# A change to a kernel

A Trainium2 kernel in Tile. Each change is traced through the code before it is run; then its result is given, and at the end why.

## The inputs

From the reference program:

~~~python
D_MODEL = 1024
BATCH = 1
SEQ = 1024
DEPTH = 1
ML_WIDTH = D_MODEL
ML_HEADS = 4
ML_HEAD_DIM = ML_WIDTH // ML_HEADS
ML_CHUNK = 128
CONV_WIDTH = 5
DA_WIDTH = D_MODEL
DA_HEADS = 8
DA_V_DIM = DA_WIDTH // DA_HEADS
DA_QK_DIM = DA_V_DIM // 2
Q_BLOCK = 128
ROPE_THETA = 10000.0
NORM_EPS = 1e-6
SEG_SIZES = (ML_WIDTH,) * 5 + (4 * ML_HEADS,) + (DA_WIDTH,) * 4 + (D_MODEL,) * 2
PROJ_WIDTH = sum(SEG_SIZES)
kernel_name = "hybrid_mlstm_diffattn_gated_block"
_drawn_inputs = setup_inputs
def setup_inputs(seed: int = 0) -> dict:
    key = jax.random.key(seed)
    ks = jax.random.split(key, 14)
    f32 = jnp.float32
    x = jax.random.normal(ks[0], (BATCH, SEQ, D_MODEL), f32)
    positions = (jnp.arange(SEQ, dtype=jnp.int32)[None, :]
                 + jax.random.randint(ks[1], (BATCH, 1), 0, 1024, dtype=jnp.int32))
    norm_g = 1.0 + 0.02 * jax.random.normal(ks[2], (DEPTH, D_MODEL), f32)
    w_in = jax.random.normal(ks[3], (DEPTH, D_MODEL, PROJ_WIDTH), f32) * D_MODEL ** -0.5
    zeros_h = jnp.zeros((ML_HEADS,), f32)
    f_off = jnp.linspace(3.0, 6.0, ML_HEADS, dtype=f32)
    gate_offsets = jnp.stack([zeros_h, f_off, zeros_h, f_off])
    ml_gate_b = 0.1 * jax.random.normal(ks[4], (DEPTH, 4, ML_HEADS), f32) + gate_offsets[None]
    ml_conv_w = jax.random.normal(ks[5], (DEPTH, CONV_WIDTH, 2 * ML_WIDTH), f32) * CONV_WIDTH ** -0.5
    ml_norm_g = 1.0 + 0.02 * jax.random.normal(ks[6], (DEPTH, ML_HEADS, ML_HEAD_DIM), f32)
    da_lambda = 0.1 * jax.random.normal(ks[7], (DEPTH, 4, DA_QK_DIM), f32)
    da_subln_g = 1.0 + 0.02 * jax.random.normal(ks[8], (DEPTH, DA_V_DIM), f32)
    gate_b = 0.02 * jax.random.normal(ks[9], (DEPTH, 2, D_MODEL), f32)
    w_branch_a = jax.random.normal(ks[10], (DEPTH, ML_WIDTH, D_MODEL), f32) * ML_WIDTH ** -0.5
    w_branch_b = jax.random.normal(ks[11], (DEPTH, DA_WIDTH, D_MODEL), f32) * DA_WIDTH ** -0.5
    w_out = jax.random.normal(ks[12], (DEPTH, D_MODEL, D_MODEL), f32) * D_MODEL ** -0.5
    final_g = 1.0 + 0.02 * jax.random.normal(ks[13], (D_MODEL,), f32)
    return {"x": x, "positions": positions, "norm_g": norm_g, "w_in": w_in,
            "ml_gate_b": ml_gate_b, "ml_conv_w": ml_conv_w, "ml_norm_g": ml_norm_g,
            "da_lambda": da_lambda, "da_subln_g": da_subln_g, "gate_b": gate_b,
            "w_branch_a": w_branch_a, "w_branch_b": w_branch_b, "w_out": w_out,
            "final_g": final_g}
def setup_inputs(seed=0):
    import zlib
    import numpy as np
    out = dict(_drawn_inputs(seed))
    spreads = {}
    factors = {'norm_g': 4.497, 'ml_norm_g': 8.0, 'da_subln_g': 8.0, 'gate_b': 8.0, 'final_g': 2.741}
    for name, (base, spread) in spreads.items():
        noise = np.random.default_rng([zlib.crc32(name.encode()), seed]).standard_normal(out[name].shape)
        drawn = base * np.exp(spread * noise) if base else spread * noise
        out[name] = __import__('jax').numpy.asarray(drawn.astype(out[name].dtype))
    for name, factor in factors.items():
        out[name] = (out[name] * factor).astype(out[name].dtype)
    return out
~~~

## The kernel

This version passes the check below. Parts that the changes do not touch are left out, as marked.

~~~python
import numpy as np
import concourse.bass as bass
import concourse.tile as tile
from concourse import mybir
from concourse.masks import make_identity
F32 = mybir.dt.float32
F32R = mybir.dt.float32r
I32 = mybir.dt.int32
AF = mybir.ActivationFunctionType
ALU = mybir.AluOpType
AX = mybir.AxisListType
S = 1024
D = 1024
EPS = 1e-6
NH_A, DH = 4, 256
# ... lines 16 to 18 left out
NB = L // 128
LAMBDA_INIT = 0.8 - 0.6 * float(np.exp(-0.0))
OFF = dict(aq=0, ak=1024, av=2048, ao=3072, az=4096, ag=5120, bq=5136, bk=6160, bv=7184, bz=8208, ga=9232, gb=10256)
# ... lines 22 to 36 left out
class Unit:
    __slots__ = ("cost", "fn", "keys", "tag", "hold", "name", "after", "lane")
    def __init__(self, cost, fn, keys=(), tag=None, hold=0.0, name=None, after=(), lane=0):
        self.cost, self.fn, self.keys = cost, fn, keys
        self.tag, self.hold, self.name, self.after, self.lane = tag, hold, name, after, lane
# ... lines 42 to 46 left out
class Weaver:
    def __init__(self):
        self.now, self.free, self.ends, self.banks, self.out, self.coming = 0.0, {}, {}, {}, [], set()
    def ready(self, u, taken=0):
        t = 0.0
        if isinstance(u, Chain):
            c, used = 0.0, {}
            for x in u.parts:
                t = max(t, self.ready(x, used.get(x.tag, 0)) - c)
                c += x.cost
                used[x.tag] = used.get(x.tag, 0) + 1
            return t
        for n, d in u.after:
            t = max(t, self.ends.get(n, INF if n in self.coming else 0.0) + d)
        if u.tag:
            held = sorted(self.free.get(u.tag, []))
            n = self.banks.get(u.tag, 1) - taken
# ... lines 64 to 66 left out
    def put(self, u):
# ... lines 68 to 73 left out
        if u.tag:
            self.free[u.tag] = (self.free.get(u.tag, []) + [self.now + u.hold])[-8:]
        if u.name:
            self.ends[u.name] = self.now
        self.out.append(u)
    def add(self, *units):
        for u in units:
            self.put(u)
    def weave(self, *lists):
        lanes = {}
        for i, un in enumerate(lists):
            total, c = sum(u.cost for u in un) or 1.0, 0.0
            for u in un:
                lanes.setdefault((i, u.lane), []).append((c / total, u))
# ... lines 88 to 96 left out
class Block:
    def __init__(self, tc, A):
# ... lines 99 to 102 left out
        self.raws = {}
        self.late = False
        self.ml, self.opening, self.ahead, self.terms, self.forms = False, True, False, {}, 0
        self.rs, self.tk, self.loaded = {}, {}, set()
        for n in ("w1", "w2", "wy", "wr"):
            setattr(self, n, _Late(self, "_" + n))
# ... lines 109 to 113 left out
    def tr(self, out, in_):
        k = in_.shape[0]
        self.t.transpose(out, in_, self.ident[0:k, 0:k])
    def rsqrt(self, pool, ssq, scale, bias, name, bufs=1, eng=None):
        v = eng or self.v
        shp = list(ssq.shape)
        t = lambda n: pool.tile(shp, F32, name=f"{name}_{n}", tag=f"rsq{n}{shp[1]}", bufs=bufs)
# ... lines 121 to 135 left out
    def col_src(self, key):
        kind = key[0]
        if kind == "w_in":
            return self.A["w_in"][0][:, key[1]:key[1] + 128]
        return self.A[kind][0][:, key[1]:key[1] + 128]
    def load_raw(self, key):
        if key in self.raws:
            return self.raws[key]
        raw = self.wpool.tile([128, 8, 128], F32, name="raw", tag="raw")
        if key[0] == "ag":
            src = self.A["w_in"][0][:, OFF["ag"]:OFF["ag"] + 16]
            self.q.dma_start(out=raw[:, :, 0:16], in_=src.rearrange("(k p) e -> p k e", p=128))
        elif key[0] in ("av", "bv"):
            o = OFF[key[0]] + 256 * key[1]
            src = self.A["w_in"][0][512 * key[2]:512 * key[2] + 512, o:o + 256]
            self.q.dma_start(out=wide(raw), in_=src.rearrange("(k p) e -> p k e", p=128))
        else:
            self.q.dma_start(out=raw, in_=self.col_src(key).rearrange("(k p) e -> p k e", p=128))
        self.raws[key] = raw
        return raw
    def load_w(self, key, nxt=None):
        if key in self.wt:
# ... lines 158 to 163 left out
        wH = self.wpool.tile([128, 8, 128], F32R, name="wH", tag="wH")
        wL = self.wpool.tile([128, 8, 128], F32R, name="wL", tag="wL")
        wHf = wH.bitcast(F32)
        if key[0] == "rope":
            _, h, half = key
            for i, seg in enumerate(("bq", "bk")):
                raw = self.load_raw(("w_in", OFF[seg] + h * 128))
                src = raw.rearrange("p k (j t i) -> p k j t i", j=2, t=2)[:, :, :, half, :]
                c = slice(64 * i, 64 * i + 64)
                vw = lambda x: x[:, :, c].rearrange("p k (j i) -> p k j i", j=2)
                self.a.copy(vw(wH), src)
                self.p.tensor_tensor(out=vw(wL), in0=src, in1=vw(wHf), op=ALU.subtract)
        elif key[0] == "ag":
            raw = self.load_raw(key)[:, :, 0:16]
            self.p.memset(wHf[:, :, 16:32], 0.0)
            self.a.copy(wH[:, :, 0:16], raw)
            self.p.tensor_tensor(out=wH[:, :, 32:48], in0=raw, in1=wHf[:, :, 0:16], op=ALU.subtract)
# ... lines 181 to 188 stand in the diff
                self.p.tensor_tensor(out=wL, in0=raw, in1=wHf, op=ALU.subtract)
            del self.raws[key]
        self.wt[key] = (wH, wL)
        if nxt and self.ahead:
            self.load_raw(("w_in", OFF["bq"] + nxt[1] * 128) if nxt[0] == "rope" else nxt)
    def pair_raws(self, p):
        if p >= len(self.pairs) or p in self.praws:
            return
        self.praws[p] = raws = []
        if self.pairs[p][0] == "v":
            pool = self.wpool if p % 2 == 0 else self.s0
            for b in range(2):
                t = pool.tile([128, 8, 128], F32, name="raw", tag="raw", **({} if p % 2 == 0 else dict(bufs=2)))
                raws.append({0: wide(t)})
                self.load_piece(p, b, 0)
            for b in (1, 0):
# ... lines 205 to 207 left out
        for seg, i in self.pairs[p]:
            pool = self.wpool if p % 2 == 0 else self.s0
            t = pool.tile([128, 8, 128], F32, name="raw", tag="raw", **({} if p % 2 == 0 else dict(bufs=2)))
            o = OFF[seg] + 128 * i
            self.q.dma_start(out=t, in_=self.A["w_in"][0][:, o:o + 128].rearrange("(k p) e -> p k e", p=128))
            raws.append(t)
    def load_piece(self, p, b, kh):
        _, seg, g = self.pairs[p]
        o = OFF[seg] + 512 * g + 256 * b
        src = self.A["w_in"][0][512 * kh:512 * kh + 512, o:o + 256]
        self.q.dma_start(out=self.praws[p][b][kh], in_=src.rearrange("(k p) e -> p k e", p=128))
    def load_wide_form(self, key):
        _, p, f = key
# ... lines 221 to 225 left out
        H, Lo = (wide(self.wpool.tile([128, 8, 128], F32R, name=n, tag=n)) for n in ("wH", "wL"))
        sub = lambda out, x, y: g.tensor_tensor(out=out, in0=x, in1=y, op=ALU.subtract)
# ... lines 228 to 231 left out
        if f == 0:
            src = r1[0]
        elif f == 1:
            src = s2
            sub(src, self.s1w, r1[0])
        elif f == 2:
            src = s13
            sub(src, r1[0], r2[0])
        elif f == 3:
            self.s1w = src = s13
            g.tensor_tensor(out=src, in0=r2[0], in1=r2[1], op=ALU.add)
        elif f == 4:
            src = r1[1]
        elif f == 5:
            src = s2
            sub(src, r1[1], src)
# ... lines 248 to 254 stand in the diff
            self.pair_raws(p + 2)
    def load_form(self, key):
        _, p, f = key
        a, g = self.a, self.p
        self.pair_raws(p)
        if p == 0:
            self.pair_raws(1)
        r1, r2 = self.praws[p]
        tag = "wH" if self.forms % 2 == 0 else "wL"
        self.forms += 1
        t = self.wpool.tile([128, 8, 128], F32R, name=tag, tag=tag)
        H, Lo = t[:, 0:4], t[:, 4:8]
        lo, hi = slice(0, 4), slice(4, 8)
        tmp = lambda n: self.s0.tile([128, 4, 128], F32, name=n, tag=n, bufs=1)
        sub = lambda out, x, y: g.tensor_tensor(out=out, in0=x, in1=y, op=ALU.subtract)
        if f == 0:
            src = r1[:, lo]
        elif f == 1:
            self.s2f = src = tmp("s2f")
            sub(src, self.s1f, r1[:, lo])
        elif f == 2:
            src = self.s13[:, hi]
            sub(src, r1[:, lo], r2[:, lo])
        elif f == 3:
# ... lines 279 to 281 left out
        elif f == 4:
            src = r1[:, hi]
        elif f == 5:
# ... lines 285 to 288 left out
        a.copy(H, src)
        (self.v if f in (0, 4, 6) else g).tensor_tensor(out=Lo, in0=src, in1=H.bitcast(F32), op=ALU.subtract)
        self.wt[key] = (H, Lo)
# ... lines 292 to 294 left out
    def pair_units(self, p, sink):
        v, a = self.v, self.a
        B = lambda half, o: (self.hH[half][:, o:o + 4], self.hL[half][:, o:o + 4])
        T = lambda i: (self.TH[i], self.TL[i])
# ... lines 299 to 301 left out
        def product(f, k0):
            bH, bL = plan()[f]
            name, first = "XXXGFGX"[f], f in (0, 3, 4)
            if k0 == 0 and first:
                box[name] = self.bank("T")
            ps = box[name]
            wH, wL = self.wt[("sw", p, f)]
            for k in range(k0, k0 + 2):
                for m, (l, r) in enumerate(((wH, bH), (wH, bL), (wL, bH))):
# ... lines 311 to 314 left out
            if f < 3:
                n = ("p1", "u2", "u3")[f]
                box[n] = u(n, 1 + (f == 1))
                a.copy(box[n], ps)
                if f == 2:
                    sink(1, 1, box["G"], box["u3"])
            elif f == 4:
                sink(0, 0, ps, box["p1"])
            elif f == 5:
                sink(0, 1, ps, box["u2"])
            elif f == 6:
                sink(1, 0, ps, None)
        return [[Unit(6 * MM, lambda f=f, k0=k0: product(f, k0), (("sw", p, f),)) for k0 in (0, 2)] for f in range(7)]
    def wide_units(self, p, sink):
        a = self.a
        B = lambda half, o: (self.hH[half][:, o:o + 4], self.hL[half][:, o:o + 4])
        T = lambda i: (self.TH[i], self.TL[i])
        plan = lambda: (B(0, 0), T(1), T(2), T(0), B(0, 4), B(1, 4), T(3))
        box = {}
        def bank(name, b):
            if name == "F":
                return self.psA.tile([128, 512], F32, name="pj", tag="pj", bufs=2)
            return self.bank("T")
        def product(f, i):
# ... lines 339 to 341 left out
            if first and i % 2 == 0:
                box[name, b] = bank(name, b)
            flat = box[name, b]
            ps = flat.rearrange("p (b e) -> p b e", b=2)[:, i % 2, :]
            wH, wL = self.wt[("sv", p, f)]
            c = slice(128 * i, 128 * i + 128)
            new = first and i % 2 == 0
            for k in range(4):
                for m, (l, r) in enumerate(((bH, wH), (bL, wH), (bH, wL))):
# ... lines 351 to 354 left out
            if f < 3:
# ... lines 356 to 361 left out
                a.copy(u, flat)
                if f == 2:
                    sink(1, 1, b, box["G", b], u)
            elif f == 4:
                sink(0, 0, b, flat, box["p1", b])
            elif f == 5:
                sink(0, 1, b, flat, box["u2", b])
            elif f == 6:
                sink(1, 0, b, flat, None)
        return [[Unit(12 * TP, lambda f=f, i=i: product(f, i), (("sv", p, f),)) for i in range(4)] for f in range(7)]
    def v_sink(self, g):
        def sink(i, j, b, ps, rest):
            t = lambda: self.s0.tile([128, 512], F32, name="tz", tag="tz", bufs=2)
            if rest is not None:
                to = self.psA.tile([128, 512], F32, name="pj", tag="pj", bufs=2) if i == j == 1 else ps
                self.v.tensor_tensor(out=to, in0=ps, in1=rest, op=ALU.add)
                ps = to
            H, Lo = t(), t() if rest is None else rest
            self.a.copy(H.bitcast(F32R), ps)
            self.v.tensor_tensor(out=Lo.bitcast(F32R), in0=ps, in1=H, op=ALU.subtract)
            for x, y in (("H", H), ("L", Lo)):
# ... lines 383 to 386 left out
    def oz_sink(self, i0):
        v, a, box = self.v, self.a, {}
        def sink(i, j, ps, rest):
# ... lines 390 to 394 left out
            if rest is not None:
                to = self.psA.tile([128, 512], F32, name="pj", tag="pj", bufs=2) if i == j == 1 else ps
# ... lines 397 to 412 left out
    def conv_sink(self, seg, n):
        v, a, p, box = self.v, self.a, self.p, {}
        def sink(i, j, ps, rest):
# ... lines 416 to 419 left out
            raw, got = box[i]
            part = raw[:, 2 + j * 512:2 + (j + 1) * 512]
            if rest is not None:
                v.tensor_tensor(out=part, in0=ps, in1=rest, op=ALU.add)
            else:
                a.copy(part, ps)
            got.append(j)
# ... lines 427 to 431 left out
            for half in range(2):
# ... lines 433 to 435 left out
                acc = self.psA.tile([128, 512], F32, name="pj", tag="pj", bufs=2)
                th = self.s0.tile([128, 512], F32, name="tz", tag="tz", bufs=2)
                a.mul(acc, raw[:, o:o + 512], w(0))
                for x in range(1, 5):
                    v.scalar_tensor_tensor(out=acc, in0=raw[:, o + x:o + x + 512], scalar=w(x), in1=acc, op0=ALU.mult, op1=ALU.add)
                a.activation(out=th, in_=acc, func=AF.Tanh, scale=0.5)
                yh, H = y[:, o:o + 512], raw[:, o:o + 512]
# ... lines 443 to 445 left out
                a.copy(H.bitcast(F32R), yh)
                self.q.dma_start(out=at(seg + "H"), in_=ch(H))
                lo = th if seg == "ak" else yh
                p.tensor_tensor(out=lo.bitcast(F32R), in0=yh, in1=H, op=ALU.subtract)
                self.q.dma_start(out=at(seg + "L"), in_=ch(lo))
        return sink
    def run(self, units):
        order = []
        for u in units:
            for k in u.keys:
                if k not in order:
                    order.append(k)
        last = {}
        for i, u in enumerate(units):
            for k in u.keys:
                last[k] = i
        nxt = 0
        for i, u in enumerate(units):
            if u.keys:
                need = max(order.index(k) for k in u.keys) + 1
                room = lambda k: sum(1 if x[0] == "sw" else 2 for x in self.wt) + (1 if k[0] == "sw" else 2) <= 6
                ahead = lambda k: nxt < need or nxt <= need + (4 if k[0] == "sw" else 1) and room(k)
                while nxt < len(order) and (order[nxt] in self.loaded or not self.opening
# ... lines 469 to 473 left out
            for k in u.keys:
# ... lines 475 to 477 left out
    def proj(self, key, half, done, H=None, name=None):
        box = {}
        step = 24 // self.PIECES
        def piece(i):
            if i == 0:
                box["ps"] = self.psA.tile([128, 512], F32, name="pj", tag="pj", bufs=2)
            ps, (wH, wL) = box["ps"], self.wt[key]
            rows = H or (lambda k: (self.hH[half][:, k, :], self.hL[half][:, k, :]))
            for n in range(i * step, (i + 1) * step):
                k, m = self.terms.get((key, half, n // 3), n // 3), n % 3
                rH, rL = rows(k)
                l, r = ((wH, rH), (wH, rL), (wL, rH))[m]
# ... lines 490 to 495 left out
    def v_units(self, seg, n, done, after=(), order=(0, 1, 2, 3)):
        box = {}
        def piece(s2, g):
            if g == 0:
                box["ps"] = self.psA.tile([128, 2, 256], F32, name="pj", tag="pj", bufs=2)
            ps = box["ps"]
            i, kh, k0 = g // 4, (g // 2) % 2, 2 * (g % 2)
            wH, wL = (wide(x) for x in self.wt[(seg, n, kh)])
            s = 2 * s2 + i
            c = slice((s % 4) * 128, (s % 4) * 128 + 128)
            for k in range(k0, k0 + 2):
                hH, hL = (x[s // 4][:, 4 * kh + k, c] for x in (self.hH, self.hL))
                for m, (l, r) in enumerate(((hH, wH), (hL, wH), (hH, wL))):
# ... lines 509 to 514 left out
    def bank(self, tag, shape=(128, 512)):
        return self.psB.tile(list(shape), F32, name=tag, tag=tag, bufs=self.banks[tag])
# ... lines 517 to 532 left out
    def norm_gain(self):
        ps = self.bank("T")
        self.tr(ps[:, 0:24], self.gin)
        self.g_in = self.const.tile([128, 8], F32, name="g_in")
        self.gbh = self.const.tile([128, 16], F32, name="gbh")
        self.v.tensor_copy(self.g_in, ps[:, 0:8])
        self.v.tensor_scalar(out=self.gbh, in0=ps[:, 8:24], scalar1=0.5, scalar2=None, op0=ALU.mult)
    def params(self):
        v, cp = self.v, self.const
        ps = self.bank("T")
        self.tr(ps[:, 0:89], self.rows)
# ... lines 544 to 549 left out
    def load_x(self, pool, half):
        if half == 0:
            self.xs = []
        for i in range(4 * half, 4 * half + 4):
            t = pool.tile([128, D], F32, name=f"x{i}", tag=f"x{i}")
            self.q.dma_start(out=t, in_=self.A["x"][0][i * 128:(i + 1) * 128, :])
            self.xs.append(t)
    def norm_a(self, i):
        pool, x = self.p0, self.xs[i]
        t = lambda n: pool.tile([128, 1], F32, name=n, tag=n, bufs=4)
        ssq, val, y = t("ssqx"), t("rsv"), t("rsy")
        sq = pool.tile([128, D], F32, name="sq", tag="sq", bufs=2)
        self.a.activation(out=sq, in_=x, func=AF.Square, accum_out=ssq)
        self.v.tensor_scalar(out=val, in0=ssq, scalar1=1.0 / D, scalar2=EPS, op0=ALU.mult, op1=ALU.add)
        self.p.tensor_tensor(out=y, in0=val, in1=self.mhalf[:, 0:1], op=ALU.pow)
        self.rs[i] = val, y
    def norm_b(self, i):
        val, y = self.rs[i]
        self.v.scalar_tensor_tensor(out=val, in0=y, scalar=y[:, 0:1], in1=val, op0=ALU.mult, op1=ALU.mult)
        self.v.tensor_scalar(out=val, in0=val, scalar1=-0.5, scalar2=1.5, op0=ALU.mult, op1=ALU.add)
    def norm_c(self, i):
        x, (val, y) = self.xs[i], self.rs[i]
# ... lines 572 to 581 stand in the diff
            self.f[k] = pool.tile([128, D], F32, name="f", tag=f"x{k}").rearrange("p (i s) -> p i s", i=2)
        self.a.mul(self.f[k][:, i], self.xps[j], self.g_in[:, j:j + 1])
    def sums_a(self, k):
        v, p, f, x = self.v, self.p, self.f[k], self.xps
        t = self.p0.tile([128, D], F32, name="t12", tag="sq", bufs=2)
        t1, t2 = t[:, 0:512], t[:, 512:1024]
        self.tk[k] = t1, t2, f[:, 0], f[:, 1]
        for h, o, y in ((0, t1, f[:, 0]), (1, t2, t1)):
            v.scalar_tensor_tensor(out=o, in0=x[k + 4 * h], scalar=self.g_in[:, k + 4 * h:k + 4 * h + 1], in1=y,
                                   op0=ALU.mult, op1=ALU.subtract)
        p.tensor_tensor(out=f[:, 0], in0=t2, in1=f[:, 0], op=ALU.subtract)
        p.tensor_tensor(out=f[:, 1], in0=f[:, 1], in1=t2, op=ALU.subtract)
        for i in (1, 0):
            self.a.copy(self.TH[i][:, k], self.tk[k][i])
    def sums_b(self, k, i):
        if i:
            for i in (2, 3):
                self.a.copy(self.TH[i][:, k], self.tk[k][i])
            return
        for i in (1, 0):
            self.sums_l(k, i)
    def sums_l(self, k, i):
        self.v.tensor_tensor(out=self.TL[i][:, k], in0=self.tk[k][i], in1=self.TH[i][:, k].bitcast(F32), op=ALU.subtract)
    def transpose_x(self, k):
        ps = self.bank("T")
        for i in range(4):
            self.tr(ps[:, i * 128:(i + 1) * 128], self.xs[4 + i][:, k * 128:(k + 1) * 128])
        self.xps[k] = ps
        self.split_h(1, k, ps)
    def split_h(self, half, k, ps):
        g = self.g_in[:, k:k + 1]
        self.a.mul(self.hH[half][:, k, :], ps, g)
        self.v.scalar_tensor_tensor(out=self.hL[half][:, k, :], in0=ps, scalar=g,
                                    in1=self.hH[half][:, k, :].bitcast(F32), op0=ALU.mult, op1=ALU.subtract)
    def lam(self, pool):
# ... lines 617 to 625 left out
        v.scalar_tensor_tensor(out=self.nlam, in0=v_e[:, 1:2], scalar=-LAMBDA_INIT, in1=v_e[:, 0:1],
                               op0=ALU.add, op1=ALU.subtract)
# ... lines 628 to 639 left out
    def angles(self, an):
        v, a = self.v, self.a
        yield
        ps = self.bank("T")
        self.tr(ps[:, 0:8], an[0:8, 672:800])
# ... lines 645 to 659 left out
        v.tensor_tensor(out=u, in0=u, in1=nh, op=ALU.subtract)
# ... lines 661 to 676 left out
        for src in (cs, sn):
            reps.append(self.big("rep")[:, 0:S].rearrange("p (k a b) -> p k a b", k=8, a=4))
# ... lines 679 to 686 left out
    def tables(self, rep, i, g):
# ... lines 688 to 691 left out
        ps = self.bank("T")
        for k in range(4):
            self.tr(ps[:, k * 128:(k + 1) * 128], rep[:, 4 * g + k].rearrange("p a b -> p (a b)"))
        self.v.tensor_scalar(out=dst[:, g * 512:(g + 1) * 512], in0=ps, scalar1=self.scol[:, 0:1], scalar2=None, op0=ALU.mult)
    def ml_gates(self):
# ... lines 697 to 707 left out
        def products(half, part):
            if part == 0:
                X["ps"] = self.psA.tile([128, 512], F32, name="pj", tag="pj", bufs=2)
# ... lines 711 to 716 left out
            if part == 1:
                gt = self.wpool.tile([128, 512], F32, name="gts", tag="gt")[0:16]
# ... lines 719 to 723 left out
        def rows():
# ... lines 725 to 741 left out
            v.tensor_tensor(out=u, in0=e, in1=u, op=ALU.subtract)
# ... lines 743 to 747 left out
            v.scalar_tensor_tensor(out=lf, in0=x, scalar=0.0, in1=u, op0=ALU.min, op1=ALU.subtract)
# ... lines 749 to 755 left out
            v.tensor_tensor(out=g, in0=ig, in1=b, op=ALU.subtract)
# ... lines 757 to 773 left out
        def chain():
            ends = X["ends"]
            ps = self.bank("T")
            for i in range(2):
                self.tr(ps[0:1, 64 * i:64 * i + 64], ends[:, i:i + 1])
# ... lines 779 to 791 left out
        def weights():
            ig, x, nx, e, u, ln, iu, one = X["slots"]
            b, g, cm, ends = nx, ig, e, X["ends"]
            ps = self.bank("T")
            self.tr(ps[0:64, 0:1], X["mr"])
# ... lines 797 to 818 left out
        def columns():
            for nm, src in X["out"].items():
                ps = self.bank("T")
                for i in range(NB):
                    self.tr(ps[:, 64 * i:64 * i + 64], src[:, i * 128:(i + 1) * 128])
# ... lines 824 to 829 left out
            ps = self.bank("T")
# ... lines 831 to 836 left out
        of = lambda g, n, cost=0.0: [Unit(cost, lambda: next(g)) for _ in range(n)]
        return [Unit(0.0, load)], mm, of(X["rows"], 9), of(chain(), 3), of(weights(), 5), of(columns(), 5, 0.2)
    def gate_units(self, seg, i):
        key = ("w_in", OFF[seg] + 128 * i)
# ... lines 841 to 845 left out
        return sum((self.proj(key, half, lambda ps, half=half: done(half, ps)) for half in range(2)), [])
# ... lines 847 to 851 left out
        key = ("w_in", OFF["bz"] + 128 * h)
        return sum((self.proj(key, half, lambda ps, half=half: done(half, ps)) for half in range(2)), [])
# ... lines 854 to 916 left out
    def da_parts(self, h, st):
# ... lines 918 to 968 left out
        def squares(t2):
# ... lines 970 to 977 left out
            if t2 == 3:
# ... lines 979 to 982 left out
                rs = self.rsqrt(w1, st["ms"], 1.0 / 128.0, zz, "rb", eng=p)
# ... lines 984 to 988 left out
        def scale(half):
            g, rs = st["g", half], st["rs"]
# ... lines 991 to 996 left out
        return dict(
            S=lambda t: Unit(6 * MM, lambda: scores(t), tag="S", hold=LAG["Sh"], name=("S", h, t), after=((("qk", h), LAG["qk"]),)),
# ... lines 999 to 1008 left out
        before = cur if t > 0 else prev
# ... lines 1010 to 1023 left out
    def ml_head(self, n, st):
# ... lines 1025 to 1039 left out
        def load_v(c):
            k = c if n % 2 == 0 else (2, 1, 0, 4)[c]
            H, Lo = st["v", c] = tuple(w2.tile([128, NB, DH + 2], F32R, name=f"v{y}", tag=f"v{y}{k}", bufs=1) for y in "HL")
# ... lines 1043 to 1119 left out
        def t_tile(tt):
# ... lines 1121 to 1124 left out
            st["h"].append(w2.tile([128, DH], F32, name="hm", tag="hm", bufs=12))
# ... lines 1126 to 1174 left out
        def pv(tt):
# ... lines 1176 to 1184 left out
            if tt == 7 or last and tt == 3:
                t0 = 4 if last and tt == 7 else 0
                rs = self.rsqrt(w2, st["ssq"][:, t0:tt + 1], 1.0 / DH, EPS, "rh")
# ... lines 1188 to 1202 left out
        do = lambda f, *x: Unit(0.0, lambda: f(*x))
# ... lines 1204 to 1209 left out
    def ml_units(self, heads, gates):
# ... lines 1211 to 1220 left out
        for n, x in enumerate(heads):
# ... lines 1222 to 1226 left out
            for t in range(8):
# ... lines 1228 to 1251 left out
                elif nx:
# ... lines 1253 to 1264 left out
                if not nx:
                    un += {4: x["g"](0), 5: x["scale"](0) + x["scale"](2), 6: x["O"](0) + x["g"](1)}.get(t, [])
                if nx:
                    un += {0: nx["v"](3), 1: nx["k"](3) + nx["gb"](0), 2: nx["k"](0) + nx["k"](2) + nx["v"](2) + nx["HL"](0),
                           3: nx["k"](1) + nx["gb"](1), 4: nx["v"](1) + nx["HL"](1), 5: nx["gb"](2), 6: nx["v"](0) + nx["HL"](2),
                           7: nx["gb"](3) + nx["HL"](3)}.get(t, [])
# ... lines 1271 to 1274 left out
    def load_y(self, src, i, slot):
        raw = self.wy.tile([128, S], F32, name="yraw", tag="yraw", bufs=4)
        self.q.dma_start(out=raw, in_=src[i])
        h, l = slot("H"), slot("L")
        self.a.copy(h, raw)
        self.v.tensor_tensor(out=l, in0=raw, in1=h.bitcast(F32), op=ALU.subtract)
        return h, l
    def slot(self, which, dt=F32R):
        pool, bufs = {"yb": (self.wy, 16), "mb": (self.wy, 8), "r": (self.wr, 16)}[which]
        return pool.tile([128, S], dt, name="sl_" + which, tag=which, bufs=bufs)
    def first_units(self, st):
        box = {}
        def piece(i, half, k):
            if k == 0:
                box[i, half] = self.bank("T")
            ps, (wH, wL), (yH, yL) = box[i, half], self.wt[("w_branch_b", 128 * i)], st["gb", k]
            c = slice(half * 512, (half + 1) * 512)
            for m, (l, r) in enumerate(((wH, yH), (wH, yL), (wL, yH))):
# ... lines 1293 to 1309 left out
    def mix_units(self, seg, st, first=0):
# ... lines 1311 to 1320 left out
        def done(i, half, ps):
# ... lines 1322 to 1328 left out
            H, Lo = st["mix", i]
            a.mul(H[:, c], m, 0.5)
            v.scalar_tensor_tensor(out=Lo[:, c], in0=m, scalar=0.5, in1=H[:, c].bitcast(F32), op0=ALU.mult, op1=ALU.subtract)
        w = "w_branch_b" if seg == "gb" else "w_branch_a"
        un = []
        for i in range(first, 8):
            un.append(Unit(0.0, lambda i=i: start(i)))
# ... lines 1336 to 1340 left out
    def load_wo(self, k, st, which):
        row = self.A["w_out"][0][k * 128:(k + 1) * 128, :]
        flat = lambda t: t.rearrange("p k e -> p (k e)")
        if which == "w":
            raw, h, l = (flat(self.wpool.tile([128, 8, 128], dt, name=f"wo{n}", tag=n))
                         for n, dt in (("raw", F32), ("wH", F32R), ("wL", F32R)))
        else:
            raw = self.wy.tile([128, D], F32, name="yraw", tag="yraw", bufs=4)
            h, l = self.slot(which), self.slot(which)
        self.q.dma_start(out=raw, in_=row)
        st["wo", k] = (h, l)
        for c in (slice(0, 512), slice(512, 1024)):
            self.a.copy(h[:, c], raw[:, c])
            self.v.tensor_tensor(out=l[:, c], in0=raw[:, c], in1=h[:, c].bitcast(F32), op=ALU.subtract)
    def out_units(self, st):
        v, a, p, q, A = self.v, self.a, self.p, self.q, self.A
        def begin():
            st["fg"] = self.slot("yb", F32)
            q.dma_start(out=st["fg"], in_=A["final_g"].rearrange("(o d) -> o d", o=1).broadcast_to([128, D]))
        def load(t):
            x = self.wy.tile([128, D], F32, name="xr", tag="tgl", bufs=2)
# ... lines 1362 to 1365 left out
        def piece(t, i, g):
# ... lines 1367 to 1371 left out
            if g == 0:
                st["ps"] = self.psA.tile([128, 512], F32, name="pj", tag="pj", bufs=2)
# ... lines 1374 to 1382 left out
            sq = self.wy.tile([128, D], F32, name="sqo", tag="yraw", bufs=4)
# ... lines 1384 to 1387 left out
            if i == n - 2:
                part = self.wy.tile([128, 1], F32, name="part", tag="part", bufs=2)
                v.tensor_reduce(out=part, in_=ssq[:, 0:n - 1], axis=AX.X, op=ALU.add)
                v.tensor_scalar(out=part, in0=part, scalar1=1.0 / D, scalar2=EPS, op0=ALU.mult, op1=ALU.add)
                st["part"] = part
            if i == n - 1:
                rs = self.rsqrt(self.wy, ssq[:, i:i + 1], 1.0 / D, st["part"], "ro")
                h = slice(512, 1024)
                a.mul(x[:, 0:512], x[:, 0:512], rs[:, 0:1])
                q.dma_start(out=A["out"][0][s, 0:512], in_=x[:, 0:512])
                v.scalar_tensor_tensor(out=x[:, h], in0=x[:, h], scalar=rs[:, 0:1], in1=fg[:, h], op0=ALU.mult, op1=ALU.mult)
                q.dma_start(out=A["out"][0][s, h], in_=x[:, h])
        un = [Unit(0.0, begin), Unit(0.0, lambda: load(0))]
# ... lines 1401 to 1404 left out
    def build(self):
        tc = self.tc
        opened = {}
        def enter(name, attr, **k):
            def f():
                cm = tc.tile_pool(name=name, bufs=1, reuse_waits="tile", **k)
                setattr(self, "_" + attr, cm.__enter__())
                setattr(self, attr, _Late(self, "_" + attr))
                opened[name] = cm
            setattr(self, attr, _Late(self, "_" + attr))
            return Unit(0.0, f)
        def banks(name, **b):
            e = enter(name, "psB", space=bass.MemoryType.PSUM)
            return Unit(0.0, lambda: (setattr(self, "banks", b), e.fn()))
        def leave(*names):
            return Unit(0.0, lambda: [opened.pop(name).__exit__(None, None, None) for name in names])
        do = lambda f, cost=0.0: Unit(cost, f)
        pool = lambda *x, **k: tc.tile_pool(*x, **k)
        with pool(name="const", bufs=1) as self.const, \
                pool(name="dram", bufs=1, space=bass.MemoryType.DRAM) as self.dram, \
                pool(name="psA", bufs=1, space=bass.MemoryType.PSUM) as self.psA, \
                pool(name="wts", bufs=1) as wp:
            E, kept = mybir.EngineType, []
            def keep(*engines):
                def f():
                    if kept:
                        kept.pop().__exit__(None, None, None)
                    if engines:
                        kept.append(tc.manual_schedule(engines=set(engines)))
                        kept[0].__enter__()
                return Unit(0.0, f)
            self.wpool = _Pool(wp, dict(raw=2, wH=3, wL=3, gt=1))
# ... lines 1437 to 1440 left out
            self.vd = {x: [[self.dram.tile([128, 512], F32, name=f"av{x}{n}_{c}") for c in range(NC)] for n in range(NH_A)] for x in "HL"}
            self.zd = {h: self.dram.tile([128, S], F32, name=f"zd{h}") for h in Z_EARLY}
            self.pairs, sinks, self.praws, self.f, self.kit = [], [], {}, {}, []
            for g in range(2):
                self.pairs.append(("v", "av", g))
                sinks.append(self.v_sink(g))
            for n in range(NH_A):
                for i, seg in enumerate(("ak", "aq")):
                    self.pairs.append(((seg, 2 * n), (seg, 2 * n + 1)))
                    sinks.append(self.conv_sink(seg, n))
                    self.pairs.append((("ao", 2 * n + i), ("az", 2 * n + i)))
                    sinks.append(self.oz_sink(2 * n + i))
            self.ident = self.const.tile([128, 128], F32, name="ident")
            make_identity(self.nc, self.ident)
            self.mhalf = self.const.tile([128, 8], F32, name="mhalf")
            self.v.memset(self.mhalf, -0.5)
            gq = [("gb", i) for i in range(8)] + [("ga", i) for i in range(8)]
            fill = lambda m: sum((self.gate_units(*gq.pop(0)) for _ in range(m)), [])
            def begin():
                self.hH = [self.hpool.tile([128, 8, 512], F32R, name=f"hH{i}") for i in range(2)]
                self.hL = [self.hpool.tile([128, 8, 512], F32R, name=f"hL{i}") for i in range(2)]
                self.TH = [self.tf.tile([128, 4, 512], F32R, name=f"TH{i}") for i in range(4)]
# ... lines 1463 to 1479 stand in the diff
                self.terms[g0[0].keys[0], 1, i] = n
            keys = [g[0].keys[0] for g in (g0, g1, g2, g3)]
            each = lambda f: (lambda *x: do(lambda: [f(*((y,) if isinstance(y, int) else y)) for y in x]))
            nA, nB, nC, tb, tx, ld = (each(f) for f in (self.norm_a, self.norm_b, self.norm_c, self.transpose_block,
# ... lines 1484 to 1492 stand in the diff
            w.add(*g2[k:], sB((3, 1), (3, 0)), sL((3, 2), (3, 3)), do(lambda: (self.params(), self.lam(self.p0))), keep(E.PE))
            w.add(do(lambda: setattr(self, "opening", False)), leave("p0"), enter("s0", "s0", side="right"))
            w.add(do(lambda: self.kit.extend(self.big("kit")[:, 0:S] for _ in range(6))), *g3)
            gl, gmm, rows, chain, weights, columns = self.ml_gates()
            gen = self.angle_loads()
            ang = [do(lambda: next(gen)) for _ in range(19)]
            more = {(3, 0): gl + gmm}
            for (i, k), step, un in (((2, 6), 1, rows[:6]), ((4, 6), 2, rows[6:]), ((6, 6), 2, chain), ((6, 13), 1, ang[:1]),
                                     ((8, 4), 2, weights), ((8, 13), 1, ang[1:2]), ((10, 4), 2, ang[2:7]), ((10, 5), 2, columns),
                                     ((12, 5), 2, ang[7:11]), ((13, 10), 1, ang[11:13]), ((14, 5), 2, ang[13:15]),
                                     ((15, 4), 2, ang[15:19])):
                for j, u in enumerate(un):
                    more.setdefault((i + 2 + (k + step * j) // 14, (k + step * j) % 14), []).append(u)
            products = [(self.pair_units if i >= 2 else self.wide_units)(i, sinks[i]) for i in range(len(self.pairs))]
            for i, x in enumerate(products + [None]):
                y = products[i - 1] if i else None
# ... lines 1509 to 1512 left out
            w.add(leave("ps0", "s0", "tf"), enter("w1", "w1", side="right"), banks("ps1", S=2, T=2))
            w.banks.update(S=1, T=2)
            qk, z = zip(*[self.da_proj(h, sts[h]) for h in range(NH_B)])
            v0 = self.da_v(0, sts[0:2])
            w.add(do(lambda: setattr(self, "ahead", True)), *qk[0], *z[0], *v0[:20])
            prev, kept_m = None, []
            for h in range(NH_B):
# ... lines 1520 to 1525 left out
                elif h % 2 == 1:
# ... lines 1527 to 1534 left out
            w.add(do(lambda: setattr(self, "late", True)))
            w.add(*more[:2 * c], end[-2], *more[2 * c:3 * c], end[-1], *more[3 * c:])
            w.add(leave("ps1", "w1", "tab"))
            w.add(enter("w2", "w2", side="right"), banks("ps2", T=2, SS=1, PO=1, I=1))
            rest = fill(len(gq))
            cut = len(rest) - 2 * self.PIECES
            ml, late = self.ml_units([self.ml_head(n, stm[n]) for n in range(NH_A)], rest[:cut])
            w.add(do(lambda: setattr(self, "ml", True)), *ml)
# ... lines 1543 to 1545 left out
            w.add(do(lambda: setattr(self, "ml", False)), leave("ps2", "w2"), enter("wy", "wy", side="right"), banks("ps3", T=6))
            yb = lambda x: self.slot("yb")
            loads = [do(lambda k=k: st3.__setitem__(("gb", k), self.load_y(self.yb, k, yb)), 1.0) for k in range(8)]
            group, passB = self.first_units(st3), self.mix_units("gb", st3, GROUP)
            w.add(*loads[:4], *[do(lambda i=i: self.load_w(("w_branch_b", 128 * i))) for i in range(2)], *rest[8:12], *loads[4:], *rest[12:])
            w.add(leave("h"), enter("wr", "wr"), *group)
            r = lambda x: self.slot("r")
            loads = [do(lambda k=k: st3.__setitem__(("ga", k), self.load_y(self.ya, k, r)), 1.0) for k in range(4)]
# ... lines 1554 to 1556 left out
            w.add(*[do(lambda k=k: st3.__setitem__(("ga", k), self.load_y(self.ya, k, yb))) for k in range(4, 8)])
            passA = self.mix_units("ga", st3)
            loads = [do(lambda k=k: self.load_wo(k, st3, "yb"), 1.0) for k in range(3)]
# ... lines 1560 to 1562 left out
            w.add(*[do(lambda k=k: self.load_wo(k, st3, "w")) for k in (3, 4)])
            w.add(*passA[2 * k - 2 * self.PIECES:])
            w.add(*[do(lambda k=k: self.load_wo(k, st3, "r")) for k in (5, 6, 7)])
            w.add(*self.out_units(st3))
            w.add(leave("ps3"), leave("wr"), leave("wy"), keep())
# ... lines 1568 to 1571 left out
        self.pool, self.bufs = pool, bufs
    def tile(self, shape, dt, name=None, tag=None):
        return self.pool.tile(shape, dt, name=name, tag=tag, bufs=self.bufs[tag])
# ... lines 1575 to 1577 left out
    def tile(self, *x, **k):
        return getattr(self.owner, self.attr).tile(*x, **k)
_INS = ["x", "positions", "norm_g", "w_in", "ml_gate_b", "ml_conv_w", "ml_norm_g", "da_lambda", "da_subln_g", "gate_b",
        "w_branch_a", "w_branch_b", "w_out", "final_g"]
def kernel(**inputs):
# ... lines 1583 to 1586 left out
    def add(name, a):
        arrays[f"in_{name}_dram"] = a
        args[name] = nc.dram_tensor(f"in_{name}_dram", a.shape, mybir.dt.from_np(a.dtype), kind="ExternalInput").ap()
# ... lines 1590 to 1592 left out
    args["out"] = nc.dram_tensor("out_dram", (1, S, D), F32, kind="ExternalOutput").ap()
# ... lines 1594 to 1597 left out
~~~

## The check

Each version is built for the chip and then run in the instruction-level simulator with its race detector on. The run must end, and the outputs must be finite and agree with the reference within bounds. A version can fail by a data race, a semaphore race, a deadlock, NaN or inf, wrong values, a read of memory that it has not written, or a refusal by the build. The simulator fills memory that was never written with NaN and refuses most reads of bytes that still belong to an earlier tile. Tile gives a tile its slot at its first write; tiles of one tag take their slots in the order in which the code first writes them, while other ready work may be reordered; a deadlock over slots is found when the kernel is built.

## Change 1, to the kernel above

~~~diff
--- before.py
+++ after.py
@@ -181,8 +181,15 @@
             del self.raws[key]
         else:
             raw = self.load_raw(key)
-            self.a.copy(wH, raw)
-            if self.opening or self.ml:
+            if self.opening and self.quick.get(key, 2) == 1:
+                for k in range(0, 8, 2):
+                    self.p.tensor_copy(wH[:, k:k + 2], raw[:, k:k + 2])
+            else:
+                self.a.copy(wH, raw)
+            if self.opening and key in self.quick:
+                for k in (0, 4):
+                    self.v.tensor_tensor(out=wL[:, k:k + 4], in0=raw[:, k:k + 4], in1=wHf[:, k:k + 4], op=ALU.subtract)
+            elif self.opening or self.ml:
                 for k in range(8):
                     self.p.tensor_tensor(out=wL[:, k], in0=raw[:, k], in1=wHf[:, k], op=ALU.subtract)
             else:
@@ -248,7 +255,7 @@
         else:
             src = r2[1]
         a.copy(H, src)
-        (self.v if f in (0, 4, 6) else g).tensor_tensor(out=Lo, in0=src, in1=H.bitcast(F32), op=ALU.subtract)
+        (self.v if f in (0, 4, 6) or p == 0 and f in (1, 3) else g).tensor_tensor(out=Lo, in0=src, in1=H.bitcast(F32), op=ALU.subtract)
         self.wt[key] = (H, Lo)
         if f == 5:
             del self.praws[p]
@@ -572,10 +579,13 @@
         self.v.tensor_scalar(out=x, in0=x, scalar1=y[:, 0:1], scalar2=val[:, 0:1], op0=ALU.mult, op1=ALU.mult)
     def transpose_block(self, i):
         if i == 0:
-            pj = [self.psA.tile([128, 512], F32, name="pj", tag="pj", bufs=2) for _ in range(2)]
-            self.xps = pj + [self.bank("T") for _ in range(6)]
-        for k in range(8):
+            self.xps = [self.bank("T") for _ in range(6)] + [self.psA.tile([128, 512], F32, name="pj", tag="pj", bufs=2)]
+        for k in range(7):
             self.tr(self.xps[k][:, i * 128:(i + 1) * 128], self.xs[i][:, k * 128:(k + 1) * 128])
+    def transpose_last(self):
+        self.xps.append(self.bank("T"))
+        for i in range(4):
+            self.tr(self.xps[7][:, i * 128:(i + 1) * 128], self.xs[i][:, 896:1024])
     def first_part(self, pool, j):
         k, i = j % 4, j // 4
         if i == 0:
@@ -1463,17 +1473,20 @@
                 self.TL = [self.tf.tile([128, 4, 512], F32R, name=f"TL{i}") for i in range(4)]
                 self.load_x(self.p0, 0)
                 self.load_small(self.p0)
-                self.load_raw(keys[0])
+                self.norm_gain()
+            def then():
+                raw = self.raws[keys[0]] = self.wpool.tile([128, 8, 128], F32, name="raw", tag="raw")
+                self.v.tensor_copy(raw[:, 0, 0:1], self.rs[0][0])
+                self.q.dma_start(out=raw, in_=self.col_src(keys[0]).rearrange("(k p) e -> p k e", p=128))
                 self.load_x(self.p0, 1)
                 self.load_raw(keys[1])
                 self.load_rest(self.p0)
-                self.norm_gain()
             sts = [dict() for _ in range(NH_B)]
             stm = [dict() for _ in range(NH_A)]
             st3 = {}
             w = Weaver()
             w.add(enter("h", "hpool"), enter("tab", "tab", side="right"), enter("tf", "tf", side="right"),
-                  enter("p0", "p0", side="right"), banks("ps0", T=6), keep(E.PE, E.Activation, E.DVE, E.Pool), do(begin))
+                  enter("p0", "p0", side="right"), banks("ps0", T=6), keep(E.PE, E.Activation, E.DVE, E.Pool, E.SP), do(begin))
             k = self.PIECES
             g0, g1, g2, g3 = (self.z_units(h) for h in Z_EARLY)
             for i, n in enumerate((0, 4, 1, 5, 2, 6, 3, 7)):
@@ -1484,9 +1497,10 @@
                                                         self.transpose_x, lambda i: self.load_w(keys[i])))
             sA, sB, sL = each(self.sums_a), each(self.sums_b), each(self.sums_l)
             sp, fp = each(lambda i: self.split_h(0, i, self.xps[i])), each(lambda j: self.first_part(self.p0, j))
-            w.add(nA(0), nB(0), nC(0), tb(0), nA(1), nB(1), nA(2), nC(1), tb(1), nB(2), nA(3), nC(2), tb(2), nB(3), nC(3), tb(3))
-            w.add(ld(0), sp(0), fp(0), *[sp(i) for i in range(1, 8)], fp(1), nA(4), ld(1), nA(5), *g0[:k])
-            w.add(nB(4), nC(4), nA(6), nB(5), nC(5), nA(7), ld(2), fp(2, 3, 4, 5, 6, 7), nB(6), nC(6), nB(7), nC(7), *g1[:k])
+            self.quick = {keys[1]: 1, keys[2]: 2}
+            w.add(nA(0), do(then), nB(0), nC(0), tb(0), nA(1), nB(1), nA(2), nC(1), tb(1), nB(2), nA(3), nC(2), tb(2), nB(3), nC(3), tb(3))
+            w.add(ld(0), sp(0), fp(0), sp(1), g0[0], do(self.transpose_last), *[sp(i) for i in range(2, 8)], fp(1), nA(4), ld(1), nA(5), *g0[1:k])
+            w.add(nB(4), nC(4), nA(6), ld(2), nB(5), nC(5), nA(7), fp(2, 3, 4, 5, 6, 7), nB(6), nC(6), nB(7), nC(7), *g1[:k])
             w.add(*g2[:4], tx(0, 4, 1, 5), *g2[4:6], sA(0), tx(2, 6), *g2[6:k])
             w.add(*g0[k:k + 4], tx(3, 7), sB((0, 1)), *g0[k + 4:k + 7], sB((0, 0)), sA(1), sL((0, 2), (0, 3)), g0[k + 7])
             w.add(sB((1, 1), (1, 0)), sA(2), sL((1, 2), (1, 3)), ld(3), *g1[k:], sB((2, 1), (2, 0)), sA(3), sL((2, 2), (2, 3)))
~~~

### Trace

1. Hunks in order.
   - `load_w`: while `opening`, a key with `quick` 1 gets its `wH` rounded on Pool in four slices. Keys in `quick` get `wL` from DVE in two halves. Tags raw, wH, wL.
   - `load_wide_form`: for pair 0, forms 1 and 3 move the `Lo` subtraction from Pool to DVE.
   - `transpose_block`: `xps` becomes six "T" banks plus one "pj". Blocks 0 to 6 only are transposed there. A new `transpose_last` takes another "T" and transposes columns 896:1024 of `xs[0..3]`.
   - `begin`/`then`: `norm_gain` moves earlier. The first raw tile gets a one-column DVE write before its DMA. The second half of x, raw 1 and the rest load in `then`. SP joins `keep`.
   - Weaver lines: `self.quick` is added, `then` follows `nA(0)`, `g0[0]` and `transpose_last` stand between `sp(1)` and `sp(2)`, and `ld(2)` moves earlier.

2. The `load_w` hunk. Would a Pool or DVE operand be illegal? `wH`, `wL` and `raw` are all SBUF, and the slices `[:, 0:2]`, `[:, 2:4]`, `[:, 4:6]`, `[:, 6:8]` cover all eight k. The `wL` halves 0:4 and 4:8 cover it too, and read `wHf`, the bitcast of the same tile, written just before. The dependency from Pool to DVE is tracked by tile. `self.quick` is set before the `w.add` that contains `ld(0)`. For `keys[0]`, `get(key, 2)` gives 2, so ACT copies and the old Pool branch follows. Nothing is left unwritten.

3. The `load_wide_form` hunk. DVE reads `src` and `H` in SBUF, and writes `Lo` in SBUF. For f=1, `src` is `s2`, written by Pool; for f=3 it is `s13`, written by Pool. Both are ordinary producer to consumer edges on tracked tiles. This closes.

4. `then`. Who writes `rs[0][0]` before the copy? `norm_a(0)` writes `val` on DVE and stores `self.rs[0] = val, y`, and `nA(0)` is ahead of `do(then)`. `raw[:, 0, 0:1]` is [128, 1], the same as `val`. The DMA then overwrites all of raw, a tracked write after write. `self.raws[keys[0]]` is filled, so `load_w(keys[0])` finds it. Raw has two slots: key 0, key 1, and `ld(2)`'s raw takes key 0's after `ld(0)` has read it. SP in program order holds x0..x3, raw 0, x4..x7, raw 1, rest; none of those needs a later consumer. This closes.

5. PSUM counts. `psA` has pj bufs=2 and `psB` has T=6, eight banks in all. "T" tiles in first-write order: norm_gain's ps is T number 0; `xps[0..5]` are numbers 1 to 6; `transpose_last`'s is number 7. Number 0 is freed by the DVE writes into `g_in` and `gbh`, which depend, through the transpose, only on the small load and `ident`. So number 6 (`xps[5]`) can take its bank, and all six banks are then held by `xps[0..5]`. Number 7 must wait for one of these to be released.
   "pj": `xps[6]` takes one bank, `g0[0]` the other. `g1`'s pj waits for one of these two to be released; `xps[6]`'s readers `sp(6)` and `fp(6)` are both earlier in the code. The pj side closes.

6. Is `g0[0]` ready where it stands? With `k = self.PIECES`, `g0[0]` is the first piece of half 0. The slicing `g0[k:k+4]`, `g0[k+4:k+7]`, `g0[k+7]` suggests eight pieces per half, so step is 3 and the piece uses k=0 only, `hH[0][:, 0, :]` and `hL[0][:, 0, :]`. `sp(0)` writes both. The weight comes from `ld(0)`. Another bank receives the transposes that follow inside the open group, so no zero region is shared.

7. What releases an `xps` bank? `xps[0]` is read by `split_h(0, 0, xps[0])` in `sp(0)` and by `first_part(p0, 0)` in `fp(0)`: `self.a.mul(self.f[k][:, i], self.xps[j], self.g_in[:, j:j + 1])`. Both precede `transpose_last` in the code, which looks sufficient. The destination of that multiply needs a check of its own.

8. `first_part(0)`: k=0, i=0, so `self.f[k] = pool.tile([128, D], F32, name="f", tag=f"x{k}")` asks for tag "x0" in `p0`. The pool is opened with `bufs=1` by `enter`. `load_x` put `xs[0]` in the same pool with `tag=f"x{i}"`, i=0, so also "x0". There is one slot. The tile f[0] can be given it only after `xs[0]` is released, which needs all of `xs[0]`'s accessors done.
   Before the change the last access of `xs[0]` was `tb(0)` in the first `w.add`, well before `fp(0)`. Now `transpose_last` reads `self.xs[i][:, 896:1024]` for i=0, and it stands after `fp(0)` in `ld(0), sp(0), fp(0), sp(1), g0[0], do(self.transpose_last)`.

9. Does another order free it? The release of `xs[0]` needs `transpose_last`'s first transpose on PE. That transpose writes "T" number 7, which needs a released bank. `xps[0]` needs the ACT multiply of `fp(0)`, which is the instruction waiting for "x0". `xps[1]` needs `fp(1)`, later on ACT; `xps[2..5]` need `fp(2)` to `fp(5)`, later still. `keep(E.PE, E.Activation, E.DVE, E.Pool, E.SP)` holds ACT in code order, so none passes `fp(0)`. No "T" bank can come free.
   The ring is: `fp(0)` waits for slot x0; x0 waits for the transpose of `xs[0]`; that waits for a "T" bank; every such bank waits for `fp(0)` or an ACT instruction behind it. Even without ACT's fixed order, `xps[0]` itself closes the ring. It would open for another tile only if `fp(1)` or a later one passed `fp(0)`, which the manual schedule forbids.

10. Could it instead be a read of replaced bytes? Slots are given at the first write and only after the old tile's accessors, so `f[0]` is not placed while `xs[0]` has a reader outstanding. The overwriting that would give stale or foreign data is held off, and the hold-off is exactly what blocks. For x1, `fp(1)` comes after `transpose_last`, so only block 0 is affected; one is enough. The meaning of `reuse_waits="tile"` is not printed, and leaves some room for a different report.

11. Weighing. The weights, the new raw write, the pj banks and the early norm gain hold. The slot cycle between tag "x0" in `p0` and tag "T" in `psB` is independent of timing and is reached in the opening phase, while the kernel is being built. The forecast is that the build finds a deadlock over slots at the multiply of `fp(0)` against the transposes of `transpose_last`.

Verdict before the run: it deadlocks (chance of passing: 4 in 100).

### Result

The version deadlocked.

~~~text
DeadlockException: Deadlock detected!
Tile f_324 (needed by I-325, InstActivation from kernel.py::593) is waiting for a slot of tag 'x0' of pool 'p0' (bufs=1); all of that tag's slots are held by x0_198.
Tile T_332 (needed by I-333, InstMatmult from kernel.py::116) is waiting for a slot of tag 'T' (without tag= or offset=, a tile's tag is its name) of pool 'ps0' (bufs=6); all of that tag's slots are held by T_246, T_247, T_248, T_249, T_250, T_251.
Tile raw_613 (needed by I-614, InstDMACopy from kernel.py::153) is waiting for a slot of tag 'raw' (without tag= or offset=, a tile's tag is its name) of pool 'wts' (bufs=2); all of that tag's slots are held by raw_233, raw_409.
If the tiles on a line above must be live at the same time, raise bufs= for their tag or give some of them another tag.
  line 1608, in kernel: with tile.TileContext(nc) as tc:
~~~

## Trying a fix

Steps 8 and 9 found it: `f_324` is `f[0]`, blocked by `x0_198`, which `transpose_last` still reads; `T_332` is its bank, and `T_246` to `T_251` are `xps[0..5]`. `raw_613` only follows. `f[0]` needs space outside x0 to x3; "sq" has a second slot.

~~~diff
--- before.py
+++ after.py
@@ -590,5 +590,5 @@
         k, i = j % 4, j // 4
         if i == 0:
-            self.f[k] = pool.tile([128, D], F32, name="f", tag=f"x{k}").rearrange("p (i s) -> p i s", i=2)
+            self.f[k] = pool.tile([128, D], F32, name="f", tag=f"x{k}" if k else "sq", bufs=1 if k else 2).rearrange("p (i s) -> p i s", i=2)
         self.a.mul(self.f[k][:, i], self.xps[j], self.g_in[:, j:j + 1])
     def sums_a(self, k):
~~~

`fp(0)` can now run while `xs[0]` lives, so `xps[0]` frees the bank for `transpose_last`; `fp(1)` already follows it. The risk is tag "sq": `nA(4)` to `nA(7)` share one slot, `sA(1)` reuses the first `t12` after `sB((0, 0))`, and `sA(2)` comes after `sL((0, 2), (0, 3))`. No space is added. Left-out lines or a fault hidden later remain the doubt. Chance of passing: 86 in 100.

The patched version passed the check.

The run confirms that the slot ring is gone and that the check reports nothing behind it; the patched version was not run on a chip. For the check the patch cures the fault, and no hunk is taken back. It gives up one of the two "sq" slots from `fp(0)` until `sL((0, 2), (0, 3))`, so `nA(4)` to `nA(7)` rotate through the other. No hunk was tested alone.

## Why change 1 failed

A tile gets its slot at its first write, as the stated check says, and only once all accessors of the tile that held the slot are done, which is how Tile works. A read moved later, behind the tile's other accesses, therefore also moves the point from which its slot can be reused. Before the change `xs[0]` had its last reader in `tb(0)`, ahead of `fp(0)`, so the slot was free in time.

On a chip. The build stops while the instructions are being ordered, so no program exists and nothing reaches a chip.

The trace in hindsight. The forecast was right, by the right cause. Step 8 decided it, with the bank count of step 5.

Step 9 is false where it says the ring "would open for another tile only if `fp(1)` or a later one passed `fp(0)`". `fp(1)` to `fp(3)` need tags x1 to x3, whose `xs` tiles `transpose_last` also reads, and `fp(4)` and `fp(5)` write `f[0]` and `f[1]`. Passing `fp(0)` would not free any of the six banks.

Step 6 rested on a guess of eight pieces, since `PIECES` is not printed. Step 10's doubt over `reuse_waits="tile"` is settled: the build reported the slot cycle. The patched version shows that steps 2 to 5 hid no fault this check reports.

To carry over. When a read of a tile is moved later, check whether a later tile of the same tag needs that tile's slot for a first write ahead of the moved read. If it does, check whether the read, through its output's slot or in any other way, must wait for the instruction so blocked or for one held behind it.
